# A change to a kernel

A Trainium2 kernel in raw Bass for eight cores. Each change is traced through the code before it is run; then its result is given, and at the end why.

## The inputs

From the reference program:

~~~python
D_MODEL = 2048
BATCH = 4
SEQ = 2048
DEPTH = 1
DEC_BATCH = 128
DEC_SEQ = 4
N_META = 16
CONV_W = 4
D_LRU = D_MODEL
LRU_HEADS = 16
LRU_HEAD_DIM = D_LRU // LRU_HEADS
LRU_C = 8.0
D_SSD = D_MODEL
SSD_HEAD_DIM = 64
SSD_HEADS = D_SSD // SSD_HEAD_DIM
SSD_GROUPS = 4
SSD_STATE = 128
SSD_CHUNK = 128
D_BC = SSD_GROUPS * SSD_STATE
D_CONV_SSD = D_SSD + 2 * D_BC
D_MIX = D_LRU + D_SSD
D_IN_PROJ = 2 * D_LRU + D_SSD + D_CONV_SSD + SSD_HEADS
D_FF = 4 * D_MODEL
EPS = 1e-6
def setup_inputs(seed: int = 0) -> dict:
    key = jax.random.key(seed)
    ks = jax.random.split(key, 32)
    f32 = jnp.float32
    def nrm(k, shape, scale):
        return jax.random.normal(k, shape, f32) * scale
    a0 = jax.random.uniform(ks[10], (DEPTH, D_LRU), f32, 0.9, 0.999)
    s = a0 ** (1.0 / LRU_C)
    lru_lambda = jnp.log(s) - jnp.log1p(-s)
    dt0 = jnp.exp(jax.random.uniform(ks[14], (DEPTH, SSD_HEADS), f32, np.log(1e-3), np.log(1e-1)))
    dt_bias = dt0 + jnp.log(-jnp.expm1(-dt0))
    return {
        "x_prompt": nrm(ks[0], (BATCH, SEQ, D_MODEL), 1.0),
        "x_sample": nrm(ks[1], (DEC_BATCH, DEC_SEQ, D_MODEL), 1.0),
        "state_lru_h": nrm(ks[2], (DEPTH, DEC_BATCH, D_LRU), 0.5),
        "state_lru_conv": nrm(ks[3], (DEPTH, DEC_BATCH, CONV_W - 1, D_LRU), 1.0),
        "state_ssd": nrm(ks[4], (DEPTH, DEC_BATCH, SSD_HEADS, SSD_HEAD_DIM, SSD_STATE), 0.1),
        "state_ssd_conv": nrm(ks[5], (DEPTH, DEC_BATCH, CONV_W - 1, D_CONV_SSD), 1.0),
        "meta_tokens": nrm(ks[6], (N_META, D_MODEL), 1.0),
        "g_mix": 1.0 + nrm(ks[7], (DEPTH, D_MODEL), 0.02),
        "w_in": nrm(ks[8], (DEPTH, D_MODEL, D_IN_PROJ), D_MODEL ** -0.5),
        "conv_lru_w": nrm(ks[9], (DEPTH, CONV_W, D_LRU), CONV_W ** -0.5),
        "conv_lru_b": nrm(ks[11], (DEPTH, D_LRU), 0.02),
        "lru_wa": nrm(ks[12], (DEPTH, LRU_HEADS, LRU_HEAD_DIM, LRU_HEAD_DIM), LRU_HEAD_DIM ** -0.5),
        "lru_ba": nrm(ks[13], (DEPTH, LRU_HEADS, LRU_HEAD_DIM), 0.02),
        "lru_wx": nrm(ks[15], (DEPTH, LRU_HEADS, LRU_HEAD_DIM, LRU_HEAD_DIM), LRU_HEAD_DIM ** -0.5),
        "lru_bx": nrm(ks[16], (DEPTH, LRU_HEADS, LRU_HEAD_DIM), 0.02),
        "lru_lambda": lru_lambda,
        "g_lru_out": 1.0 + nrm(ks[17], (DEPTH, D_LRU), 0.02),
        "conv_ssd_w": nrm(ks[18], (DEPTH, CONV_W, D_CONV_SSD), CONV_W ** -0.5),
        "conv_ssd_b": nrm(ks[19], (DEPTH, D_CONV_SSD), 0.02),
        "dt_bias": dt_bias,
        "a_log": jnp.log(jax.random.uniform(ks[20], (DEPTH, SSD_HEADS), f32, 1.0, 16.0)),
        "d_skip": 1.0 + nrm(ks[21], (DEPTH, SSD_HEADS), 0.1),
        "g_ssd_out": 1.0 + nrm(ks[22], (DEPTH, D_SSD), 0.02),
        "w_out": nrm(ks[23], (DEPTH, D_MIX, D_MODEL), D_MIX ** -0.5),
        "g_mlp": 1.0 + nrm(ks[24], (DEPTH, D_MODEL), 0.02),
        "w_up": nrm(ks[25], (DEPTH, D_MODEL, D_FF), D_MODEL ** -0.5),
        "w_down": nrm(ks[26], (DEPTH, D_FF, D_MODEL), D_FF ** -0.5),
        "g_final": 1.0 + nrm(ks[27], (D_MODEL,), 0.02),
    }
~~~

## The kernel

This version passes the check below. Parts that the changes do not touch are left out, as marked.

~~~python
import numpy as np
import concourse.bass as bass
import concourse.mybir as mybir
from concourse.bass_utils import run_bass_kernel_spmd
from contextlib import ExitStack
F32 = mybir.dt.float32
BF16 = mybir.dt.bfloat16
AF = mybir.ActivationFunctionType
ALU = mybir.AluOpType
MUL, ADD, SUB = ALU.mult, ALU.add, ALU.subtract
D = 2048
NPRE = 1040
# ... lines 13 to 16 left out
C_CSW, C_CSB, C_GSSD, C_DSK, C_DTB, C_ALOG, C_FLAG, C_GFIN, NCOLS = 176, 272, 296, 312, 328, 329, 330, 336, 352
PW, TW = 347, 364
PT = [(0, PW), (PW, PW), (2 * PW, NPRE - 2 * PW)]
MT = [(0, TW), (TW, TW), (2 * TW, TW)]
TT = [(0, TW), (TW, TW), (2 * TW, NU - 2 * TW)]
# ... lines 22 to 27 left out
def round_list(part):
    if part == 0:
        return [(k, 0, t) for k in "PM" for t in ("B", 0, 1)] + [("DP", 0, 0), ("DM", 0, 0)] + \
               [(k, 0, t) for t in (2, 3) for k in "PM"] + [("M", 0, "C")]
    z = [("Z", part - 1, j) for j in range(4)]
    if part < 4:
        return z + [(k, part, t) for t in ("B", 0, 1, 2, 3) for k in "PM"] + [("M", part, "C")]
# ... lines 35 to 37 left out
ROUNDS = [round_list(p) for p in range(6)]
JOBS = [[(key, ti) for key in r for ti in range(3)] for r in ROUNDS]
ORDER = [key for r in ROUNDS for key in r]
HEAD0 = 12
def slab_key(key):
    kind, g, t = key
    return ("x" if kind in "PM" else kind, g, t)
SLAB_ORDER, LAST_USE, CONV_AFTER, CONV_NO, P_NO, M_NO = [], {}, {}, {}, {}, {}
for _i, _key in enumerate(ORDER):
# ... lines 47 to 51 left out
    if _key[0] == "P":
        P_NO[_key] = len(P_NO)
    if _key[0] == "M":
        M_NO[_key] = len(M_NO)
# ... lines 56 to 64 stand in the diff
PRE_N = [None] + [[12 + (11 * c) // 3 for c in range(9)]] * 3 + [[12 + 9 * (c // 2) + 4 * (c % 2) for c in range(9)]]
POST_N = [None] + [[n + 2 for n in PRE_N[1]]] * 3 + [[n + 2 for n in PRE_N[4]]]
SEG_N = [None] + [[9] + [n + 1 for n in PRE_N[p][:-1]] for p in range(1, 5)]
EXP_N = [None] + [[n + (1 - n) % 3 for n in SEG_N[p]] for p in range(1, 5)]
# ... lines 69 to 77 left out
def w_tile(k):
    kind, g, t = SLAB_ORDER[k]
# ... lines 80 to 86 left out
    return {"B": 64 + g, "C": 68 + g}.get(t, 48 + 4 * g + (t if t in (0, 1, 2, 3) else 0))
def ssd_channel(g, t):
    return {"B": 16 + g, "C": 20 + g}.get(t, 4 * g + (t if t in (0, 1, 2, 3) else 0))
# ... lines 90 to 92 left out
    def ev(self, *name):
        self.n += self.step
        self.at[name] = self.n
        return self.handle, self.step
class Waits:
    def __init__(self, engine):
        self.engine, self.seen = engine, {}
    def wait_ge(self, sem, *name):
        if self.engine is None or sem is None:
            return
        value = sem.at[name]
        if self.seen.get(sem, 0) < value:
            self.seen[sem] = value
            self.engine.wait_ge(sem.handle, value)
# ... lines 107 to 120 left out
def build():
    nc = bass.Bass("TRN2", target_bir_lowering=False)
    def din(name, shape, dt=F32):
        return nc.dram_tensor(name, list(shape), dt, kind="ExternalInput").ap()
    def dout(name, shape, dt=F32):
        return nc.dram_tensor(name, list(shape), dt, kind="ExternalOutput").ap()
# ... lines 127 to 153 left out
    with ExitStack() as st:
# ... lines 155 to 164 left out
        PE, AC, DV, PO = sem("pe_done"), sem("act_done"), sem("dve_done"), sem("pool_done")
# ... lines 166 to 185 left out
        def stage(pe, act, dve, pool, sp):
# ... lines 187 to 194 left out
            with nc.Block() as block:
                @block.tensor
                def _(e):
                    pe(e, Waits(e))
                @block.scalar
                def _(e):
                    act(e, Waits(e))
                @block.vector
                def _(e):
                    dve(e, Waits(e))
                @block.gpsimd
                def _(e):
                    pool(e, Waits(e))
                @block.sync
                def _(e):
                    sp(e, Waits(e))
        class Arena:
            def __init__(self):
                self.off = 0
            def alloc(self, shape, dt):
                n = int(np.prod(shape[1:]))
                nb = n * (2 if dt == F32 else 1)
                off = (self.off + 31) // 32 * 32
                assert off + nb <= NAR, ("arena overflow", off, nb)
                v = arena_t[:, off:off + nb]
                if dt == F32:
                    v = v.bitcast(F32)
                if shape[0] < 128:
                    v = v[0:shape[0]]
                if len(shape) == 3:
                    v = v.rearrange("p (a b) -> p a b", a=shape[1])
                elif len(shape) == 4:
                    v = v.rearrange("p (a b c) -> p a b c", a=shape[1], b=shape[2])
                self.off = off + nb
                return v
            def alloc2(self, shape, dt):
                return [self.alloc(shape, dt) for _ in range(2)]
        A = Arena()
        cols = A.alloc([128, NCOLS], F32)
# ... lines 234 to 249 left out
        PH_BASE = A.off
# ... lines 251 to 258 left out
        def const_pool(e, w):
# ... lines 260 to 262 left out
            for name, t_, n in (("idb", ident_b, 128), ("idf", ident_f, 32)):
                e.memset(t_, 1.0).then_inc(*PO.ev(name, 0))
                w.wait_ge(PO, name, 0)
                e.affine_select(out=t_, in_=t_, pattern=[[-1, n]], compare_op=ALU.is_equal, fill=0.0, base=0,
                                channel_multiplier=1).then_inc(*PO.ev(name, 1))
            e.memset(mask, 1.0).then_inc(*PO.ev("mk", 0))
            w.wait_ge(PO, "mk", 0)
            e.affine_select(out=mask, in_=mask, pattern=[[1, 128]], compare_op=ALU.is_ge, fill=0.0, base=0,
                            channel_multiplier=-1).then_inc(*PO.ev("mk", 1))
            e.memset(mask_s, 1.0).then_inc(*PO.ev("ms", 0))
            w.wait_ge(PO, "ms", 0)
            e.affine_select(out=ms3, in_=ms3, pattern=[[4, 16], [1, 4]], compare_op=ALU.is_ge, fill=0.0, base=0,
                            channel_multiplier=-1).then_inc(*PO.ev("ms", 1))
            w.wait_ge(PO, "ms", 1)
            e.affine_select(out=ms3, in_=ms3, pattern=[[-4, 16], [0, 4]], compare_op=ALU.is_ge, fill=0.0, base=0,
                            channel_multiplier=1).then_inc(*PO.ev("ms", 2))
            e.memset(seqmask, 1.0).then_inc(*PO.ev("sq", 0))
            w.wait_ge(PO, "sq", 0)
            e.affine_select(out=seqmask, in_=seqmask, pattern=[[-4, 16]], compare_op=ALU.is_ge, fill=0.0, base=0,
                            channel_multiplier=1).then_inc(*PO.ev("sq", 1))
            w.wait_ge(PO, "sq", 1)
            e.affine_select(out=seqmask, in_=seqmask, pattern=[[4, 16]], compare_op=ALU.is_ge, fill=0.0, base=3,
                            channel_multiplier=-1).then_inc(*PO.ev("sq", 2))
        def const_act(e, w):
            w.wait_ge(C_IN, "cols")
            e.activation(out=cneg, in_=cols[:, C_LAM:C_LAM + 16], func=AF.Exp, scale=-1.0).then_inc(*AC.ev("cn0"))
            e.activation(out=acol, in_=cols[0:32, C_ALOG:C_ALOG + 1], func=AF.Exp).then_inc(*AC.ev("ac0"))
            w.wait_ge(AC, "cn0")
            e.activation(out=cneg, in_=cneg, func=AF.Ln, bias=1.0, scale=1.0).then_inc(*AC.ev("cn1"))
# ... lines 292 to 301 left out
        A.off = PH_BASE
        wsl = [A.alloc([128, 16, 128], BF16) for _ in range(NSLAB)]
        YB = A.off
        ybuf = A.alloc([128, 16, NU], F32)
        MISC = A.off
        A.off = YB
        xnP = A.alloc([128, 16, NPRE], BF16)
        xnM = A.alloc([128, 16, NM], BF16)
        urP = A.alloc2([128, 1044], BF16)
        urM = A.alloc2([128, 1140], BF16)
        dg = A.alloc2([128, 4, 128], BF16)
# ... lines 313 to 316 left out
        MISC_END = A.off
        tailst = A.alloc2([128, 67], F32)
        LB = A.off
        xsP = A.alloc([128, 4, 3 * PW], BF16)
        BsP = A.alloc([128, 3 * PW], BF16)
# ... lines 322 to 327 stand in the diff
        xlm = A.alloc([128, NM], BF16)
        ram, iim, mm = (A.alloc([128, NM], F32) for _ in range(3))
        gl = A.alloc2([128, NU], BF16)
        gw = [A.alloc([128, 2, 128], BF16) for _ in range(3)]
        LRU_SMALL = A.off
        hsfin = A.alloc([128, 16, 16], F32)
# ... lines 334 to 340 stand in the diff
        rs = A.alloc2([128, TW], F32)
        dtw = A.alloc([128, 16, 32], BF16)
        A.off = XB
        dtT, dA, acum = (A.alloc([32, NPRE + NU], F32) for _ in range(3))
# ... lines 345 to 347 left out
        A.off = XB
        Rb = A.alloc([128, 8, 128], F32)
        seg = A.alloc([128, 8, 128], F32)
        Eo = A.alloc2([128, 8, 128], BF16)
        Lm = A.alloc2([128, 8, 128], BF16)
        cbt = A.alloc2([128, 256], BF16)
        xdt = A.alloc2([128, 512], BF16)
        xw = A.alloc2([128, 512], BF16)
# ... lines 356 to 358 left out
        uo = [A.alloc([128, 4, 128], BF16) for _ in range(NUO)]
# ... lines 360 to 364 left out
        CH_END = A.off
# ... lines 366 to 370 left out
        SAMPLES_END = A.off
        A.off = XB
        stb = [A.alloc([128, 16, 128], F32) for _ in range(3)]
        stT = [A.alloc([128, 2048], BF16) for _ in range(3)]
        Bm = A.alloc2([64, 512], BF16)
# ... lines 376 to 378 left out
        assert A.off <= CH_END, (A.off, CH_END)
        A.off = XB
        uS = A.alloc([128, 16, NU], BF16)
        US_END = A.off
        A.off = LB
        uL = A.alloc([128, 16, NU], BF16)
        assert A.off <= LRU_SMALL
        A.off = US_END
        assert US_END <= XB + 3 * 4096 + 3 * 2048
        usq_s = A.alloc([128, 16, 64], BF16)
        rstd_s = A.alloc([128, 4, 64], F32)
        S6 = A.off
        A.off = MISC
# ... lines 392 to 394 left out
        sqf = [A.alloc([128, HNU], F32) for _ in range(NSQ)]
        assert A.off <= MISC_END
        hpT, hbuf = uS, uL
        A.off = S6
        wsl += [A.alloc([128, 16, 128], BF16) for _ in range(NSLAB)]
        rl = A.alloc2([128, NU], F32)
        yt6 = A.alloc2([128, NU], F32)
        xrb = rl + [rstd2]
        sqb = [t[:, 0:HNU].bitcast(BF16) for t in yt6]
        def evac_engine(key):
            return DV if key[0] == "P" and key[1] < 4 else AC
        def bank3(b0, width):
# ... lines 407 to 412 stand in the diff
                return BsP if t == "B" else xsP[:, t, :]
            return Bs[g % 2] if t == "B" else Cs[g % 2] if t == "C" else xs[g % 2][:, t, :]
        def samples_of(u):
            return u[:, 1028:1140].rearrange("p (s j) -> p s j", j=7)
# ... lines 417 to 433 left out
        def pe_job(e, w, key, ti):
            kind = key[0]
            xn, tiles, shift = (xnP, PT, 0) if kind in ("P", "DP") else (xnM, MT, 0) if kind == "M" else (uS, TT, 0) if kind == "O" else (xnM, TT, 4)
# ... lines 437 to 449 left out
            else:
                w.wait_ge(DV, "xn", ti if xn is xnP else 3 + min(2, ti + (1 if shift else 0)))
            ps.wait_free(w, ti)
            ps.hold(ti, evac_engine(key), "ev", *key, 0 if ti < 2 else 1)
            for kc in range(16):
                i = e.matmul(out, lhsT=wt[:, kc, :], rhs=xn[:, kc, c0:c0 + n], start=kc == 0, stop=kc == 15)
            i.then_inc(*PE.ev("L", *key, ti))
        def pe_conv(e, w, key):
            kind, g, t = key
            d = dg[CONV_NO[key] % 2]
            w.wait_ge(PO, "dg", *key)
            w.wait_ge(evac_engine(key), "ev", *key, 1)
            for ti in range(3):
                ps.wait_free(w, 3 + ti)
                ps.hold(3 + ti, AC, "cv", *key)
                bk = ps_all[:, 3 + ti, :]
                if kind == "P":
                    c0, n = PT[ti]
                    u = urP[P_NO[key] % 2]
# ... lines 469 to 474 left out
                if kind == "M" and ti == 2:
                    w.wait_ge(PO, "ux", *key)
                    for k in range(4):
                        i = e.matmul(by_seq(bk[:, n:n + 64]), lhsT=d[:, k, :], rhs=samples_of(u)[:, :, k:k + 4], start=k == 0, stop=k == 3)
            i.then_inc(*PE.ev("cv", *key))
        def pe_gate(e, w, kind, h, which):
            tiles, xl = (PT, xlp) if kind == "P" else (TT, xlm)
            w.wait_ge(GW_IN[h % 3], "gw", h)
            w.wait_ge(AC, "cv", kind, 4, h)
            for ti, (c0, n) in enumerate(tiles):
# ... lines 485 to 509 left out
        def pe_first_b(e, w, g):
            for b, cs in ((3, (1, 2, 3, 4)), (4, (5, 6, 7, 8)), (5, (0,))):
                ps.wait_free(w, b)
                ps.hold(b, AC, "bt9", g, b)
                w.wait_ge(AC, "cv", "P", g, "B")
# ... lines 515 to 518 left out
        def pe_first_x(e, w, g, c):
# ... lines 520 to 523 left out
            w.wait_ge(AC, "cv", "P", g, 3)
# ... lines 525 to 527 left out
        def pe_first_state(e, w, g, c):
# ... lines 529 to 535 left out
            e.matmul(ps_all[:, 5, :], lhsT=Bt9[0:q, c, :], rhs=xw[c % 2][0:q, :], start=c == 0, stop=c == 8).then_inc(*PE.ev("sup", g, c))
# ... lines 537 to 548 left out
        def pe_chunk_pre(e, w, g, c, before):
# ... lines 550 to 555 left out
            if c == 0:
                w.wait_ge(AC, "cv", "M", g, "C")
# ... lines 558 to 587 left out
        def pe_decode(e, w, m):
# ... lines 589 to 592 left out
            if x == 0:
                w.wait_ge(SX_IN[q % 3], "stT", q)
                w.wait_ge(PO, "st", 3)
                for ch in range(16):
                    i = e.matmul(ps_all[:, b, 4 * ch:4 * ch + 4], lhsT=stT[q % 3][:, 128 * ch:128 * ch + 128], rhs=Cs_s[:, ch // 4, 4 * q:4 * q + 4], start=True, stop=True)
            else:
                w.wait_ge(DV, "Bm", q)
                for j in range(4):
                    ch = 4 * (x - 1) + j
                    i = e.matmul(ps_all[:, b, 128 * j:128 * j + 128], lhsT=xw_s[:, 128 * ch:128 * ch + 128], rhs=Bm[q % 2][:, 128 * (x - 1):128 * x], start=True, stop=True)
            i.then_inc(*PE.ev("dec", m))
        def pe_samples_ssq(e, w):
# ... lines 605 to 607 left out
            for ch in range(16):
                i = e.matmul(ps_all[:, 6, 64 * (ch // 4):64 * (ch // 4) + 64], lhsT=ones_b, rhs=usq_s[:, ch, :], start=ch % 4 == 0, stop=ch % 4 == 3)
            i.then_inc(*PE.ev("ussq_s"))
        def pe_lru_ssq(e, w, h):
            w.wait_ge(AC, "sqb", h)
            for ti, (t0, nt) in enumerate(TT):
# ... lines 614 to 618 left out
        def mix_pe(e, w):
            for t in range(3):
                pe_sums(e, w, t, range(16))
            for p in range(6):
                for n, (key, ti) in enumerate(JOBS[p]):
                    pe_job(e, w, key, ti)
# ... lines 625 to 631 stand in the diff
                            pe_gate(e, w, "M", 15, n - 1)
                        if n - 2 in LSQ_N:
                            pe_lru_ssq(e, w, LSQ_N[n - 2])
                    if p in (0, 5):
# ... lines 636 to 639 left out
                    if n in POST_N[p]:
                        pe_chunk_post(e, w, p - 1, POST_N[p].index(n), SSQ_N[p].get(n - 2))
                    if n in PRE_N[p]:
                        pe_chunk_pre(e, w, p - 1, PRE_N[p].index(n), SSQ_N[p].get(n))
# ... lines 644 to 647 left out
                    if p == 4 and n >= HEAD0:
# ... lines 649 to 651 left out
                        if i == 3:
                            pe_conv(e, w, ("P", 4, h))
                        if i in (4, 5):
                            pe_gate(e, w, "P", h, i - 4)
# ... lines 656 to 668 left out
        def act_rstd(e, w, t):
# ... lines 670 to 672 left out
            if t >= 2:
                w.wait_ge(DV, "xn", t - 2)
            e.activation(out=r, in_=ps_all[:, 6 + t % 2, 0:n], func=AF.Ln, bias=epsc[:, 0:1], scale=1.0 / D).then_inc(*AC.ev("ln", t))
            w.wait_ge(AC, "ln", t)
            e.activation(out=r, in_=r, func=AF.Exp, scale=-0.5).then_inc(*AC.ev("rs", t))
        def act_evac(e, w, key, piece):
            kind, g, t = key
            w.wait_ge(PE, "L", *key, 1 + piece)
            if kind == "M":
                u, m = urM[M_NO[key] % 2], M_NO[key]
                if m >= 2:
                    w.wait_ge(PE, "cv", *M_ORDER[m - 2])
                if piece == 0:
                    i = e.copy(out=u[:, 0:2 * TW].rearrange("p (b t) -> p b t", b=2), in_=ps_all[:, 0:2, 0:TW])
                else:
                    e.copy(out=u[:, 2 * TW:1028], in_=ps_all[:, 2, 0:300])
                    e.copy(out=samples_of(u)[:, :, 3:7], in_=by_seq(ps_all[:, 2, 300:364]))
                    if m >= 2:
                        w.wait_ge(TL_OUT[m % 2], "tail", m - 2)
# ... lines 692 to 698 stand in the diff
                    i = e.copy(out=u[:, 3 + 2 * PW:3 + NPRE], in_=ps_all[:, 2, 0:NPRE - 2 * PW])
            elif kind == "O":
                if piece == 0:
                    i = e.copy(out=ybuf[:, t, 0:2 * TW].rearrange("p (b t) -> p b t", b=2), in_=ps_all[:, 0:2, 0:TW])
                else:
                    i = e.copy(out=ybuf[:, t, 2 * TW:NU], in_=ps_all[:, 2, 0:NU - 2 * TW])
            elif kind in "ZG":
                if kind == "Z":
                    dst, func = zs[:, t, :], AF.Silu
                    if g:
                        w.wait_ge(DV, "ya", g - 1, 8)
                        w.wait_ge(PO, "st", g - 1)
# ... lines 711 to 718 left out
            else:
                wd, c0, n = (PW, 0, NPRE) if kind == "DP" else (TW, NPRE, NU)
                w.wait_ge(DV, "xn", 5)
                bias = cols[0:32, C_DTB:C_DTB + 1]
                if piece == 0:
                    i = e.activation(out=dtT[:, c0:c0 + 2 * wd].rearrange("p (b t) -> p b t", b=2), in_=ps_all[0:32, 0:2, 0:wd], func=AF.Exp, bias=bias, scale=1.0)
# ... lines 725 to 730 stand in the diff
            wd = PW if kind == "P" else TW
            if g == 4:
                if kind == "P":
                    dst = xlp
                    if t:
                        w.wait_ge(DV, "q", "P", t - 1)
# ... lines 737 to 740 left out
                e.activation(out=thirds(dst, wd), in_=bank3(3, wd), func=AF.Identity, bias=cols[:, C_CLB + t:C_CLB + t + 1], scale=1.0).then_inc(*AC.ev("cv", *key))
                return
            ch = ssd_channel(g, t)
            if kind == "P" and g:
                w.wait_ge(PE, "sup", g - 1, 8)
            if kind == "M" and g >= 2:
                w.wait_ge(DV, "ya", g - 2, 8)
                w.wait_ge(PO, "st", g - 2)
            e.activation(out=thirds(dst_of(key), wd), in_=bank3(3, wd), func=AF.Silu, bias=cols[:, C_CSB + ch:C_CSB + ch + 1], scale=1.0).then_inc(*AC.ev("cv", *key))
        def act_dt_log(e, w):
            for k in ("DP", "DM"):
                w.wait_ge(AC, "ev", k, 0, 0, 1)
            e.activation(out=dtT, in_=dtT, func=AF.Ln, bias=1.0, scale=1.0).then_inc(*AC.ev("dtl"))
        def act_dt_decay(e, w):
            w.wait_ge(DV, "dbias")
            for c, (c0, q) in enumerate(PCH):
                i = e.activation(out=dA[:, c0:c0 + q], in_=acum[:, c0:c0 + q], func=AF.Exp, bias=dbias[:, c:c + 1], scale=-1.0)
            i.then_inc(*AC.ev("wP"))
            for c in range(8):
                c0 = NPRE + 128 * c
                i = e.activation(out=dA[:, c0:c0 + 128], in_=acum[:, c0:c0 + 128], func=AF.Exp, bias=acum[:, c0 + 127:c0 + 128], scale=-1.0)
            i.then_inc(*AC.ev("wM"))
            e.activation(out=decs, in_=acum[:, NPRE:NPRE + 1024].rearrange("p (c t) -> p c t", c=8)[:, :, 127], func=AF.Exp).then_inc(*AC.ev("decs"))
            c0 = NPRE + SQ0
# ... lines 765 to 800 left out
        def act_chunk_rstd(e, w, g, c):
            w.wait_ge(AC, "ssq", g, c)
            e.activation(out=ssq, in_=ssq, func=AF.Ln, bias=epsc[:, 0:1], scale=1.0 / 512).then_inc(*AC.ev("uln", g, c))
            w.wait_ge(AC, "uln", g, c)
            e.activation(out=ssq, in_=ssq, func=AF.Exp, scale=-0.5).then_inc(*AC.ev("urs", g, c))
# ... lines 806 to 808 left out
        def act_samples_rstd(e, w):
            w.wait_ge(PE, "ussq_s")
            e.activation(out=rstd_s, in_=ps_all[:, 6, 0:256].rearrange("p (g t) -> p g t", g=4), func=AF.Ln, bias=epsc[:, 0:1], scale=1.0 / 512).then_inc(*AC.ev("rs_s", 0))
            w.wait_ge(AC, "rs_s", 0)
            e.activation(out=rstd_s, in_=rstd_s, func=AF.Exp, scale=-0.5).then_inc(*AC.ev("rs_s", 1))
# ... lines 814 to 818 left out
        def act_lru_rstd(e, w):
            w.wait_ge(PE, "lssq", 15)
            e.activation(out=rstdL[:, 0:2 * TW].rearrange("p (b t) -> p b t", b=2), in_=ps_all[:, 3:5, 0:TW], func=AF.Ln, bias=epsc[:, 0:1], scale=1.0 / D)
            e.activation(out=rstdL[:, 2 * TW:NU], in_=ps_all[:, 5, 0:NU - 2 * TW], func=AF.Ln, bias=epsc[:, 0:1], scale=1.0 / D).then_inc(*AC.ev("lnL"))
            w.wait_ge(AC, "lnL")
            e.activation(out=rstdL, in_=rstdL, func=AF.Exp, scale=-0.5).then_inc(*AC.ev("rsL"))
# ... lines 825 to 845 left out
        def act_gate(e, w, kind, h, which):
            n, wd = (NPRE, PW) if kind == "P" else (NU, TW)
            dst = ((rap, iip) if kind == "P" else (ram, iim))[which]
            bias = (hba, hbx)[which][:, h:h + 1]
# ... lines 850 to 852 left out
            e.activation(out=thirds(dst, wd), in_=bank3(3, wd), func=AF.Tanh, bias=bias, scale=0.5).then_inc(*AC.ev("gate", kind, h, which))
        def act_decay(e, w, kind, h):
            r = rap[:, 0:NPRE] if kind == "P" else ram[:, 0:NU]
            w.wait_ge(AC, "gate", kind, h, 0)
            e.activation(out=r, in_=r, func=AF.Exp, bias=hc[:, h:h + 1], scale=hc[:, h:h + 1]).then_inc(*AC.ev("a", kind, h))
        def act_root(e, w, kind, h):
            m = mp[:, 0:NPRE] if kind == "P" else mm[:, 0:NU]
            w.wait_ge(DV, "aa", kind, h)
            e.activation(out=m, in_=m, func=AF.Sqrt, bias=1.0, scale=-1.0).then_inc(*AC.ev("root", kind, h))
        def mix_act(e, w):
# ... lines 863 to 866 left out
            for p in range(6):
                for n, (key, ti) in enumerate(JOBS[p]):
                    if evac_engine(key) is AC and ti:
# ... lines 870 to 882 left out
                        if n in LSQ_N:
                            act_lru_square(e, w, LSQ_N[n])
                        continue
                    if n in RSTD_N[p]:
# ... lines 887 to 893 stand in the diff
                            act_dt_log(e, w)
                        if key == ("M", 0, 3) and ti == 2:
                            act_dt_decay(e, w)
                        continue
                    act_first(e, w, p - 1, n)
                    if n in POST_N[p]:
                        act_chunk_post(e, w, p - 1, POST_N[p].index(n))
                    if n - 1 in POST_N[p][:8]:
                        act_chunk_square(e, w, p - 1, POST_N[p].index(n - 1))
                    if n in PRE_N[p]:
                        act_chunk_pre(e, w, p - 1, PRE_N[p].index(n), SSQ_N[p].get(n))
                    if p == 4 and n == LAST_SSQ_N:
                        act_chunk_ssq(e, w, 3, 7)
                    if p == 4 and n >= HEAD0:
# ... lines 908 to 910 left out
                        if i == 3:
                            act_conv(e, w, ("P", 4, h))
                        if i in (4, 5):
                            act_gate(e, w, "P", h, i - 4)
                        if i == 5:
                            if h:
                                act_decay(e, w, "M", h - 1)
                            act_decay(e, w, "P", h)
                        if i == 8:
# ... lines 920 to 922 left out
                            act_root(e, w, "P", h)
# ... lines 924 to 928 left out
        def dve_xn(e, w, t, kcs):
            c0, n = XT[t]
            dst = xnP if t < 3 else xnM
            for kc in kcs:
                w.wait_ge(AC, "rs", t)
                i = e.scalar_tensor_tensor(out=dst[:, kc, c0:c0 + n], in0=xst[t % 3][:, kc, 0:n], scalar=cols[:, C_GMIX + kc:C_GMIX + kc + 1], in1=rs[t % 2][:, 0:n], op0=MUL, op1=MUL)
                if kc == 15:
                    i.then_inc(*DV.ev("xn", t))
        def dve_evac(e, w, key, piece):
# ... lines 938 to 944 stand in the diff
                i = e.tensor_copy(out=u[:, 3 + 2 * PW:3 + NPRE], in_=ps_all[:, 2, 0:NPRE - 2 * PW])
            i.then_inc(*DV.ev("ev", *key, piece))
        def dve_dt(e, w):
            w.wait_ge(AC, "dtl")
            e.tensor_scalar(out=dA, in0=dtT, scalar1=acol[:, 0:1], scalar2=None, op0=MUL).then_inc(*DV.ev("dA"))
            w.wait_ge(DV, "dA")
            for c0, q in PCH + [(NPRE + 128 * c, 128) for c in range(8)]:
                i = e.tensor_tensor_scan(out=acum[:, c0:c0 + q], data0=ones_f[0:32, 0:q], data1=dA[:, c0:c0 + q], initial=0.0, op0=MUL, op1=ADD)
            c0 = NPRE + SQ0
            a3, d3 = by_seq(acum[:, c0:c0 + 64]), by_seq(dA[:, c0:c0 + 64])
            e.tensor_copy(out=a3[:, :, 0], in_=d3[:, :, 0]).then_inc(*DV.ev("sc", 0))
            for t in range(1, 4):
                w.wait_ge(DV, "sc", t - 1)
                e.tensor_tensor(out=a3[:, :, t], in0=a3[:, :, t - 1], in1=d3[:, :, t], op=ADD).then_inc(*DV.ev("sc", t))
            w.wait_ge(DV, "sc", 3)
            e.tensor_tensor(out=d3, in0=a3[:, :, 3:4].to_broadcast([32, 16, 4]), in1=a3, op=SUB).then_inc(*DV.ev("sd"))
            e.tensor_copy(out=dbias[:, 8:9], in_=acum[:, NPRE - 1:NPRE]).then_inc(*DV.ev("db", 8))
            for c in range(7, -1, -1):
# ... lines 963 to 965 left out
                if c:
                    i = e.tensor_tensor(out=dbias[:, c:c + 1], in0=dbias[:, c + 1:c + 2], in1=last, op=ADD)
                else:
                    i = e.scalar_tensor_tensor(out=dbias[:, 0:1], in0=dbias[:, 1:2], scalar=cols[0:32, C_FLAG:C_FLAG + 1], in1=last, op0=MUL, op1=ADD)
                i.then_inc(*(DV.ev("db", c) if c else DV.ev("dbias")))
        def dve_dt_weights(e, w):
            w.wait_ge(AC, "wP")
            e.tensor_tensor(out=dA[:, 0:16], in0=dA[:, 0:16], in1=dtT[:, 0:16], op=MUL)
            e.scalar_tensor_tensor(out=dA[:, 16:NPRE], in0=dA[:, 16:NPRE], scalar=cols[0:32, C_FLAG:C_FLAG + 1], in1=dtT[:, 16:NPRE], op0=MUL, op1=MUL).then_inc(*DV.ev("wP"))
            w.wait_ge(AC, "wM")
            e.tensor_tensor(out=dA[:, NPRE:NPRE + SQ0], in0=dA[:, NPRE:NPRE + SQ0], in1=dtT[:, NPRE:NPRE + SQ0], op=MUL).then_inc(*DV.ev("wM"))
            w.wait_ge(AC, "wS")
            e.tensor_tensor(out=dA[:, NPRE + SQ0:], in0=dA[:, NPRE + SQ0:], in1=dtT[:, NPRE + SQ0:], op=MUL).then_inc(*DV.ev("wS"))
# ... lines 979 to 990 left out
        def dve_first_x(e, w, g, c):
# ... lines 992 to 994 left out
            if c >= 2:
                w.wait_ge(PE, "sup", g, c - 2)
# ... lines 997 to 1004 left out
        def dve_first(e, w, g, n):
            for c in {4: (0, 1), 5: (2, 3), 6: (4, 5), 7: (6, 7), 8: (8,)}.get(n, ()):
                dve_first_x(e, w, g, c)
            if n == 9:
                w.wait_ge(PE, "sup", g, 8)
# ... lines 1010 to 1056 left out
        def dve_chunk_post(e, w, g, c):
# ... lines 1058 to 1060 left out
            if c < 8:
                w.wait_ge(PE, "su", g, c)
                w.wait_ge(DV, "hd", g, c)
                e.tensor_tensor(out=hT, in0=hT, in1=ps_all[:, 7, :], op=ADD).then_inc(*DV.ev("h", g, c))
# ... lines 1065 to 1098 left out
        def dve_decode(e, w, m):
# ... lines 1100 to 1113 left out
            for j in range(4):
                ch = 4 * (x - 1) + j
# ... lines 1116 to 1124 left out
        def dve_samples(e, w):
# ... lines 1126 to 1128 left out
            e.tensor_tensor(out=yo, in0=yo, in1=ysum, op=ADD).then_inc(*DV.ev("ys", 1))
            w.wait_ge(DV, "ys", 1)
            w.wait_ge(PO, "st", 3)
# ... lines 1132 to 1135 left out
        def dve_q(e, w, kind, h):
            x, r, i_, m = lru(kind)
            w.wait_ge(AC, "gate", kind, h, 1)
            e.scalar_tensor_tensor(out=i_, in0=i_, scalar=1.0, in1=x, op0=ADD, op1=MUL).then_inc(*DV.ev("q", kind, h))
# ... lines 1140 to 1153 left out
        def dve_scan(e, w, kind, h):
            x, r, i_, m = lru(kind)
            w.wait_ge(DV, "bt", kind, h)
            if kind == "P":
                e.tensor_tensor_scan(out=m, data0=r, data1=m, initial=0.0, op0=MUL, op1=ADD).then_inc(*DV.ev("scan", "P", h))
                w.wait_ge(DV, "scan", "P", h)
                e.tensor_tensor(out=tmpc[:, h:h + 1], in0=m[:, NPRE - 1:NPRE], in1=m[:, 15:16], op=SUB).then_inc(*DV.ev("hd", h))
                w.wait_ge(DV, "hd", h)
                e.scalar_tensor_tensor(out=h0col[:, h:h + 1], in0=tmpc[:, h:h + 1], scalar=fcol, in1=m[:, 15:16], op0=MUL, op1=ADD).then_inc(*DV.ev("hs", "P", h))
# ... lines 1163 to 1169 left out
            e.tensor_tensor(out=m0, in0=m0, in1=tmp16, op=ADD).then_inc(*DV.ev("s1", h))
            e.memset(r0, 0.0).then_inc(*DV.ev("s2", h))
            w.wait_ge(DV, "s2", h)
            w.wait_ge(DV, "hs", "P", h)
            e.tensor_tensor_scan(out=m, data0=r, data1=m, initial=h0col[:, h:h + 1], op0=MUL, op1=ADD).then_inc(*DV.ev("scan", "M", h))
# ... lines 1175 to 1181 left out
        def mix_dve(e, w):
            for t in range(2):
                e.memset(urP[t][:, 0:3], 0.0)
            for t in range(3):
                dve_xn(e, w, t, range(16))
            for p in range(5):
                for n, (key, ti) in enumerate(JOBS[p]):
                    if evac_engine(key) is DV and ti:
# ... lines 1190 to 1203 left out
                    if n in POST_N[p]:
                        dve_chunk_post(e, w, p - 1, POST_N[p].index(n))
                    if n in PRE_N[p]:
                        dve_chunk_pre(e, w, p - 1, PRE_N[p].index(n))
                    if n in RSTD_N[p]:
                        dve_chunk_norm(e, w, *RSTD_N[p][n])
                    if n in SEG_N[p]:
                        dve_seg(e, w, p - 1, SEG_N[p].index(n))
                    if p == 4 and n >= HEAD0:
# ... lines 1213 to 1224 left out
                        if i == 2 and h:
                            dve_bt(e, w, "P", h - 1)
                        if i == 3 and h:
                            dve_scan(e, w, "P", h - 1)
                            dve_q(e, w, "M", h - 1)
                        if i == 6:
                            dve_q(e, w, "P", h)
                            if h:
                                dve_aa(e, w, "M", h - 1)
                            dve_aa(e, w, "P", h)
# ... lines 1235 to 1237 left out
            dve_bt(e, w, "P", 15)
            dve_scan(e, w, "P", 15)
# ... lines 1240 to 1249 left out
            kind, g, t = SLAB_ORDER[k]
            src = w_out[t, :, 2048:4096] if kind == "O" else w_in[w_tile(k)]
            e.dma_start(out=wsl[k % NSLAB], in_=src.rearrange("p (k n) -> p k n", k=16)).then_inc(*W_IN[k % NSLAB].ev("wi", k))
        def pool_diag(e, w, key):
# ... lines 1254 to 1264 stand in the diff
            if m >= 2:
                w.wait_ge(PE, "cv", *M_ORDER[m - 2])
            if g == 4:
                w.wait_ge(LC_IN, "lc")
                src = lcT[:, t, :]
            else:
                w.wait_ge(SC_IN, "sc")
                src = scT[:, ssd_channel(g, t), :]
            e.tensor_copy(out=samples_of(urM[m % 2])[:, :, 0:3], in_=src.rearrange("p (s j) -> p s j", j=3)).then_inc(*PO.ev("ux", *key))
        def pool_stash(e, w, g):
            w.wait_ge(AC, "ev", "Z", g, 3, 1)
            w.wait_ge(AC, "cv", "M", g, "C")
            e.tensor_copy(out=zs_s[:, 4 * g:4 * g + 4, :], in_=zs[:, :, SQ0:NU])
            e.tensor_copy(out=Cs_s[:, g, :], in_=Cs[g % 2][:, SQ0:NU]).then_inc(*PO.ev("st", g))
# ... lines 1279 to 1288 left out
        def chunks_done(w):
            w.wait_ge(DV, "ya", 3, 8)
            w.wait_ge(PO, "st", 3)
            w.wait_ge(PH_OUT, "pssd", 3)
            for m in (29, 30, 31):
                w.wait_ge(UO_OUT[m % NUO], "uo", m)
        def mix_pool(e, w):
            e.dma_start(out=dtw, in_=w_dt.rearrange("p (k n) -> p k n", k=16)).then_inc(*DW_IN.ev("dtw"))
            for k in range(NSLAB):
                pool_slab(e, w, k)
# ... lines 1299 to 1311 stand in the diff
                        for h in range(3):
                            pool_gate_w(e, w, h)
                    if 1 <= p <= 4 and n == 12:
                        pool_stash(e, w, p - 1)
                    if p == 4 and n >= HEAD0:
                        h, i = (n - HEAD0) // 9, (n - HEAD0) % 9
                        if i == 0:
                            pool_diag(e, w, ("P", 4, h))
                        if i == 5:
                            pool_diag(e, w, ("M", 4, h))
# ... lines 1322 to 1329 left out
        def sp_x(e, w, t):
# ... lines 1331 to 1333 left out
            if t >= 3:
                w.wait_ge(DV, "xn", t - 3)
            for c in range(4):
                e.dma_start(out=xst[t % 3][:, 4 * c:4 * c + 4, 0:wd], in_=src[:, 4 * c * wd:(4 * c + 4) * wd].rearrange("p (k t) -> p k t", k=4)).then_inc(*X_IN[(t % 3) * 4 + c].ev("x", t, c))
        def sp_tail(e, w, key):
# ... lines 1339 to 1341 left out
            e.dma_start(out=o_tail[t if g == 4 else 16 + ssd_channel(g, t)], in_=tailst[m % 2]).then_inc(*TL_OUT[m % 2].ev("tail", m))
        def sp_dt(e, w):
            w.wait_ge(DV, "sd")
            e.dma_start(out=ac_dram, in_=acum[:, NPRE:NPRE + NU]).then_inc(*AC_OUT.ev("ac"))
# ... lines 1346 to 1380 left out
        def mix_sp(e, w):
            for t in range(6):
                sp_x(e, w, t)
            for p in range(5):
                for n, (key, ti) in enumerate(JOBS[p]):
# ... lines 1386 to 1528 left out
        def s6_act(e, w):
# ... lines 1530 to 1538 left out
            for f in range(16):
                w.wait_ge(DV, "ya", f)
                e.activation(out=hpT[:, f, :], in_=ybuf[:, f, :], func=AF.Identity, scale=cols[:, C_GMLP + f:C_GMLP + f + 1]).then_inc(*AC.ev("hp", f))
# ... lines 1542 to 1552 left out
            for f in range(16):
# ... lines 1554 to 1558 left out
                e.activation(out=ybuf[:, f, :], in_=ybuf[:, f, :], func=AF.Identity, scale=cols[:, C_GFIN + f:C_GFIN + f + 1]).then_inc(*AC.ev("yg", f))
# ... lines 1560 to 1564 left out
            e.activation(out=rl[0], in_=rl[0], func=AF.Exp, scale=-0.5).then_inc(*AC.ev("frstd"))
        def s6_dve(e, w):
            def add_squares(f, src, half, whole):
                if f == 0:
                    return
                for x in range(2):
# ... lines 1571 to 1577 left out
                    e.tensor_tensor(out=a, in0=a, in1=sqf[n % NSQ], op=ADD).then_inc(*DV.ev(half, f, x))
                DV.at[whole, f] = DV.at[half, f, 1]
            for f in range(16):
                w.wait_ge(Y_IN[f % 3], "xr", f)
                w.wait_ge(AC, "ev", "O", 5, f, 1)
                e.tensor_tensor(out=ybuf[:, f, :], in0=ybuf[:, f, :], in1=xrb[f % 3], op=ADD).then_inc(*DV.ev("xa", f))
# ... lines 1584 to 1591 left out
                e.tensor_tensor(out=ybuf[:, f, :], in0=ybuf[:, f, :], in1=yt6[f % 2], op=ADD).then_inc(*DV.ev("ya", f))
# ... lines 1593 to 1595 left out
            for c in range(4):
                for j in range(16):
# ... lines 1598 to 1600 left out
                    if c == 0 and j in (2, 3, 4):
                        t0, nt = TT[j - 2]
                        w.wait_ge(PE, "ms", j - 2)
                        e.tensor_scalar(out=rstd2[:, t0:t0 + nt], in0=ps_all[:, 6 + (j - 2) % 2, 0:nt], scalar1=1.0 / D, scalar2=EPS, op0=MUL, op1=ADD).then_inc(*DV.ev("ms", j - 2))
# ... lines 1605 to 1608 left out
                for f in range(16):
# ... lines 1610 to 1620 left out
                    e.tensor_tensor(out=ybuf[:, f, :], in0=ybuf[:, f, :], in1=yt6[n % 2], op=ADD).then_inc(*DV.ev("y", c, f))
# ... lines 1622 to 1677 left out
    cols = np.zeros((128, NCOLS), np.float32)
# ... lines 1679 to 1751 left out
~~~

## The check

Each version is built for the chip and then run in the instruction-level simulator with its race detector on. The run must end, and the outputs must be finite and agree with the reference within bounds. A version can fail by a data race, a semaphore race, a deadlock, NaN or inf, wrong values, a read of memory that it has not written, or a refusal by the build. The simulator fills memory that was never written with NaN and refuses most reads of bytes that still belong to an earlier tile.

## Change 1, to the kernel above

~~~diff
--- before.py
+++ after.py
@@ -56,9 +56,11 @@
     if _key[0] in "PM" and _key[1] < 4:
         CONV_AFTER[ORDER[_i + 1]] = _key
 CONVS = [CONV_AFTER[k] for k in ORDER if k in CONV_AFTER] + [(k, 4, h) for h in range(16) for k in "PM"]
-CONV_NO = {k: i for i, k in enumerate(CONVS)}
 P_ORDER, M_ORDER = list(P_NO), list(M_NO)
 SLAB_NO = {k: i for i, k in enumerate(SLAB_ORDER)}
+POOL_CONVS = [k for k in CONVS if k[0] == "P" and 1 <= k[1] < 4]
+PE_CONVS = [k for k in CONVS if k not in POOL_CONVS]
+CONV_NO = {k: i for i, k in enumerate(PE_CONVS)}
 LOAD_AFTER = {}
 for _k in range(NSLAB, len(SLAB_ORDER)):
     LOAD_AFTER.setdefault(LAST_USE[SLAB_ORDER[_k - NSLAB]], []).append(_k)
@@ -322,6 +324,8 @@
         Bt9 = A.alloc([128, 9, 128], BF16)
         xs, Bs, Cs = [A.alloc([128, 4, NM], BF16)], [A.alloc([128, NM], BF16)], [A.alloc([128, NM], BF16)]
         LB_END = A.off
+        pcv = A.alloc2([128, NPRE + 1], F32)
+        PCV_END = A.off
         A.off = LB
         xlp = A.alloc([128, 3 * PW], BF16)
         rap, iip, mp = (A.alloc([128, 3 * PW], F32) for _ in range(3))
@@ -334,7 +338,7 @@
         h0T = A.alloc([128, 16, 16], F32)
         tmp16 = A.alloc([128, 16], F32)
         lcT = A.alloc([128, 16, 48], BF16)
-        XB = max(A.off, LB_END)
+        XB = max(A.off, PCV_END)
         A.off = LB_END
         xst = [A.alloc([128, 16, TW], F32) for _ in range(3)]
         xsq = [A.alloc([128, TW], F32) for _ in range(4)]
@@ -407,6 +411,8 @@
             return ps_all[:, b0:b0 + 3, 0:width]
         def thirds(ap, width):
             return ap[:, 0:3 * width].rearrange("p (b t) -> p b t", b=3)
+        def on_pool(key):
+            return key[0] == "P" and 1 <= key[1] < 4
         def dst_of(key):
             kind, g, t = key
             if kind == "P":
@@ -625,7 +631,7 @@
                     if p == 0:
                         for t, kc in SQ_N.get(n, ()):
                             pe_sums(e, w, t, [kc])
-                    if ti == 2 and key in CONV_AFTER:
+                    if ti == 2 and key in CONV_AFTER and not on_pool(CONV_AFTER[key]):
                         pe_conv(e, w, CONV_AFTER[key])
                     if p == 5:
                         if n in (1, 2):
@@ -692,7 +698,7 @@
                     i = e.copy(out=tailst[m % 2], in_=ps_all[:, 2, 297:364])
             elif kind == "P":
                 u, m = urP[P_NO[key] % 2], P_NO[key]
-                w.wait_ge(PE, "cv", *P_ORDER[m - 2])
+                w.wait_ge(PO if on_pool(P_ORDER[m - 2]) else PE, "cv", *P_ORDER[m - 2])
                 if piece == 0:
                     i = e.copy(out=u[:, 3:3 + 2 * PW].rearrange("p (b t) -> p b t", b=2), in_=ps_all[:, 0:2, 0:PW])
                 else:
@@ -725,6 +731,12 @@
                 else:
                     i = e.activation(out=dtT[:, c0 + 2 * wd:c0 + n], in_=ps_all[0:32, 2, 0:n - 2 * wd], func=AF.Exp, bias=bias, scale=1.0)
             i.then_inc(*AC.ev("ev", *key, piece))
+        def act_pool_conv(e, w, key):
+            kind, g, t = key
+            ch = ssd_channel(g, t)
+            w.wait_ge(PO, "cv", *key)
+            w.wait_ge(PE, "sup", g - 1, 8)
+            e.activation(out=dst_of(key)[:, 0:NPRE], in_=pcv[POOL_CONVS.index(key) % 2][:, 0:NPRE], func=AF.Silu, bias=cols[:, C_CSB + ch:C_CSB + ch + 1], scale=1.0).then_inc(*AC.ev("cv", *key))
         def act_conv(e, w, key):
             kind, g, t = key
             w.wait_ge(PE, "cv", *key)
@@ -887,7 +899,9 @@
                         act_chunk_rstd(e, w, *RSTD_N[p][n])
                     if p and n in EXP_N[p]:
                         act_chunk_exp(e, w, p - 1, EXP_N[p].index(n))
-                    if ti == 2 and key in CONV_AFTER:
+                    if ti == 2 and key in CONV_AFTER and not on_pool(CONV_AFTER[key]):
+                        if p and on_pool(ORDER[ORDER.index(CONV_AFTER[key]) - 1]):
+                            act_pool_conv(e, w, ORDER[ORDER.index(CONV_AFTER[key]) - 1])
                         act_conv(e, w, CONV_AFTER[key])
                     if p == 0:
                         if key == ("DM", 0, 0) and ti == 2:
@@ -938,7 +952,7 @@
             u, m = urP[P_NO[key] % 2], P_NO[key]
             w.wait_ge(PE, "L", *key, 1 + piece)
             if m >= 2:
-                w.wait_ge(PE, "cv", *P_ORDER[m - 2])
+                w.wait_ge(PO if on_pool(P_ORDER[m - 2]) else PE, "cv", *P_ORDER[m - 2])
             if piece == 0:
                 i = e.tensor_copy(out=u[:, 3:3 + 2 * PW].rearrange("p (b t) -> p b t", b=2), in_=ps_all[:, 0:2, 0:PW])
             else:
@@ -1254,11 +1268,25 @@
             kind, g, t = key
             c = CONV_NO[key]
             if c >= 2:
-                w.wait_ge(PE, "cv", *CONVS[c - 2])
+                w.wait_ge(PE, "cv", *PE_CONVS[c - 2])
             for k in range(4):
                 col = C_CLW + 16 * k + t if g == 4 else C_CSW + 24 * k + ssd_channel(g, t)
                 i = e.tensor_scalar(out=dg[c % 2][:, k, :], in0=ident_b, scalar1=cols[:, col:col + 1], scalar2=None, op0=MUL)
             i.then_inc(*PO.ev("dg", *key))
+        def pool_conv(e, w, key):
+            kind, g, t = key
+            c = POOL_CONVS.index(key)
+            u, out = urP[P_NO[key] % 2], pcv[c % 2][:, 0:NPRE]
+            ch = ssd_channel(g, t)
+            w.wait_ge(DV, "xn", 5)
+            w.wait_ge(evac_engine(key), "ev", *key, 1)
+            if c >= 2:
+                w.wait_ge(AC, "cv", *POOL_CONVS[c - 2])
+            tap = lambda k: cols[:, C_CSW + 24 * k + ch:C_CSW + 24 * k + ch + 1]
+            e.tensor_scalar(out=out, in0=u[:, 0:NPRE], scalar1=tap(0), scalar2=None, op0=MUL).then_inc(*PO.ev("tap", 0, *key))
+            for k in range(1, 4):
+                w.wait_ge(PO, "tap", k - 1, *key)
+                e.scalar_tensor_tensor(out=out, in0=u[:, k:k + NPRE], scalar=tap(k), in1=out, op0=MUL, op1=ADD).then_inc(*(PO.ev("tap", k, *key) if k < 3 else PO.ev("cv", *key)))
         def pool_ext(e, w, key):
             kind, g, t = key
             m = M_NO[key]
@@ -1299,13 +1327,15 @@
             e.dma_start(out=scT, in_=st_sc).then_inc(*SC_IN.ev("sc"))
             for p in range(6):
                 for n, (key, ti) in enumerate(JOBS[p]):
-                    if ti == 0 and key in CONV_AFTER:
+                    if ti == 0 and key in CONV_AFTER and not on_pool(CONV_AFTER[key]):
                         pool_diag(e, w, CONV_AFTER[key])
                     if ti == 0 and key[0] == "M":
                         pool_ext(e, w, key)
                     if ti == 2:
                         for k in LOAD_AFTER.get(key, ()):
                             pool_slab(e, w, k)
+                    if ti == 2 and on_pool(key):
+                        pool_conv(e, w, key)
                     if p == 1 and n == 15:
                         w.wait_ge(DV, "xn", 5)
                         e.dma_start(out=lcT, in_=st_lc).then_inc(*LC_IN.ev("lc"))
~~~

### Trace

1. Hunks in order.
   - Tables: `CONV_NO` now numbers `PE_CONVS`; `POOL_CONVS` holds the P keys of groups 1 to 3 (15 keys).
   - Arena: `pcv`, two fp32 tiles of 1041 columns after `LB_END`; `XB = max(A.off, PCV_END)`.
   - `on_pool` predicate.
   - PE: no `pe_conv` for those keys.
   - ACT and DVE evacuation of `urP`: the reuse wait moves from PE to PO for those keys.
   - ACT: new `act_pool_conv`, called ahead of the M conv that follows.
   - Pool: `pool_diag` ring over `PE_CONVS`; new `pool_conv` (one `tensor_scalar`, three `scalar_tensor_tensor`); the loop calls it at `ti == 2`.

2. Space, in 2-byte units from LB's aligned start, with NM = 1092 and NU = 1088 (from `TW` = 364 and `urM`'s 1028 + 112). xsP ends 4164; BsP 4192 to 5233; Bt9 5248 to 6400; xs to 10768; Bs 10784 to 11876; Cs 11904 to 12996 = `LB_END`. `pcv[0]` is 13024 to 15106, `pcv[1]` 15136 to 17218 = `PCV_END`. The LRU view: xlp to 1041, rap 1056 to 3138, iip 3168 to 5250, mp 5280 to 7362, xlm 7392 to 8484, ram 8512 to 10696, iim 10720 to 12904, mm 12928 to 15112, gl 15136 to 16224 and 16224 to 17312, gw 17312 to 18080. Then come hsfin, h0T, tmp16 and lcT, so `A.off` exceeds 17218 and `XB` keeps its value. Nothing after XB moves, so there is no new arena pressure.

3. Who shares pcv's bytes? `xst[0]` (11648 units from `LB_END`), mm and gl. gw, lcT and h0T, which can be loaded as early as part 1, start at 17312 and lie clear of 17218.
   - xst: `xst[0]` serves t = 0 and t = 3. Its last DVE read is in xn 3, and `pool_conv` has `w.wait_ge(DV, "xn", 5)`. The square reads feed the sums, then `rs`, then xn. Ordered.
   - mm and gl: is a part-4 write ahead of the last pcv read? That read is `act_pool_conv` of ("P",3,3), at job ("M",3,"C"). gl is written in part 4, where each G evacuation waits for PE "L" of its job, and PE has by then waited for AC "cv" of ("P",3,3) in `pe_first_x`. DVE touches mm after waits on ACT "gate" events, also later on ACT. Closed.

4. Pool ring. Order for group 1: B (c=0), 0 (1), 1 (2), 2 (3), 3 (4). `if c >= 2: w.wait_ge(AC, "cv", *POOL_CONVS[c - 2])` makes c=2 wait for ACT's read of c=0. ACT issues that read at job ("P",1,0) ti 2, while Pool reaches c=2 at ("P",1,1) ti 2. For group 2, c=5 (B) waits for c=3, ("P",1,2), issued at ("P",1,3) ti 2. Both lie earlier in the job order.

5. Does `act_pool_conv` get called for each of the 15? `CONV_AFTER[("P",g,0)]` is ("M",g,"B"), and the ORDER entry before that is ("P",g,"B"). The same holds for 0, 1 and 2. At ("M",g,"C"), `CONV_AFTER` gives ("M",g,3), preceded by ("P",g,3). At the next Z the value is ("M",g,"C"), preceded by ("M",g,3), which is not on Pool. So each key is called exactly once, never twice. In part 1, the Z0 call finds ("M",0,"C") preceded by ("M",0,3): no call.

6. Could this stop? Pool at ("P",g,t) ti 2 waits on DV "ev" piece 1 of the same key. DVE's evacuation waits on PE "L" of that job and on PO "cv" two P keys back. ACT waits on PO "cv" of ("P",g,t) only at the next P key's ti 2. PE's M conv waits on "dg", which Pool issues at the next P key's ti 0, after `pool_conv` of ("P",g,t) and before that of ("P",g,t+1). In the loop, the slab loads at ti 2 stand before the call of `pool_conv`. Middle trip, g=2, t=1: Pool issues conv(P,2,1), ext(M,2,1), slabs, diag(M,2,1), conv(P,2,2); each needs only the same job or an earlier one. The wait on PE "sup" g-1, 8 stood in `act_conv`; it now falls three jobs later than before, still after the first-state work of the part. No cycle appears in the printed lines.

7. The `urP` slots. P number m uses slot m % 2. ("P",1,"B") is m=5 and waits for m=3, ("P",0,2), on PE. ("P",1,1), m=7, waits for m=5 on PO. ("P",4,0), m=20, waits for m=18, ("P",3,2), on PO through the changed line in `act_evac`. The DVE line has the same form. "cv" is posted by tap 3, which waited for tap 2, and so back to tap 0, so every read of u is over. WAR closed.

8. The dg ring. `pool_diag` takes `c = CONV_NO[key]` and waits for `PE_CONVS[c - 2]`; `pe_conv` picks `dg[CONV_NO[key] % 2]` from the same numbering. Across the border, ("P",4,0) follows ("M",3,"C") in `PE_CONVS`, and its c-2 is ("M",3,3). Agreed. The `ps.hold` on banks 3 to 5 goes away with the removed `pe_conv`, and so does the ACT read of those banks: `act_pool_conv` reads SBUF only. GpSimd touches no PSUM, a requirement of the Trainium skill's "PSUM — Partial Sum Buffer".

9. Values. Tap k reads `u[:, k:k + NPRE]`: the last column is 3 + 1040 = 1043 of 1044, all evacuated, and 0:3 is the zero memset. Weight column `C_CSW + 24 * k + ch` matches `pool_diag`'s, in fp32 rather than through a bf16 diagonal, so no accuracy is lost. Bias and Silu are those of `act_conv`. ACT now writes 1040 columns where `thirds` wrote 1041; column 1040 of xsP and BsP lies past NPRE and was written in group 0 anyway. Is any output column left unwritten? 0:NPRE is covered, so no.

10. Same-engine ordering on Pool. `out` is both in1 and out, and the skill's "GPSIMD Engine Reference" warns that consecutive Pool instructions do not order the cores. `w.wait_ge(PO, "tap", k - 1, *key)` stands before each later tap, on the same partitions. The first tap overwrites pcv only after the AC wait. Closed.

11. Readers of the results. `pe_first_b` waits AC "cv" P g B and `pe_first_x` waits AC "cv" P g 3. Both names are still posted by ACT, in the order B, 0, 1, 2, 3, so 3 implies the rest. The overwrite of xsP and BsP still waits for "sup" g-1, 8. A remaining wait in left-out lines on PE "cv" for a Pool key cannot be seen; every printed one is changed.

12. Legality. `tensor_scalar` on gpsimd with a [P,1] fp32 column is used by `pool_diag`. `scalar_tensor_tensor` on gpsimd is new in the printed lines; its operands are SBUF, bf16 and fp32, with an fp32 scalar column. The Trainium skill does not say whether this instruction is allowed on GpSimd. This stays open as the main build risk, with no line showing a refusal.

13. Weighing. No race, cycle, stale read or index error was found. The riskiest new access is pcv lying over `xst[0]` and later mm and gl; `w.wait_ge(DV, "xn", 5)` closes the first and the waits named in step 3 the second. A refusal of the Pool `scalar_tensor_tensor` is what remains. The forecast is that the version passes.

Verdict before the run: it passes the check (chance of passing: 77 in 100).

### Result

The version was refused by the build.

~~~text
ValueError: I-22601: Engine Pool is invalid for TensorScalarPtr instruction. Must be DVE. A scalar_tensor_tensor runs only on the Vector engine (DVE), and the compiler refuses the program. Use nc.vector.scalar_tensor_tensor
  line 209, in _: pool(e, Waits(e))
  line 1692, in pool_program: mix_pool(e, w)
  line 1338, in mix_pool: pool_conv(e, w, key)
  line 1289, in pool_conv: e.scalar_tensor_tensor(out=out, in0=u[:, k:k + NPRE], scalar=tap(k), in1=out, op0=MUL, op1=ADD).then_inc(*(PO.ev("tap", k, *key) if k < 3 else PO.ev("cv", *key)))
~~~

## Trying a fix

Step 12 named this risk: I-22601 refuses line 1289's `scalar_tensor_tensor` on Pool, which runs only on DVE. A repair that keeps the convolutions on Pool needs a Pool multiply, a Pool add and product space. The other `pcv` tile serves once ACT has read it, so the wait becomes `c - 1`.

~~~diff
--- before.py
+++ after.py
@@ -1277,15 +1277,17 @@
             kind, g, t = key
             c = POOL_CONVS.index(key)
-            u, out = urP[P_NO[key] % 2], pcv[c % 2][:, 0:NPRE]
+            u, out, prod = urP[P_NO[key] % 2], pcv[c % 2][:, 0:NPRE], pcv[(c + 1) % 2][:, 0:NPRE]
             ch = ssd_channel(g, t)
             w.wait_ge(DV, "xn", 5)
             w.wait_ge(evac_engine(key), "ev", *key, 1)
-            if c >= 2:
-                w.wait_ge(AC, "cv", *POOL_CONVS[c - 2])
+            if c:
+                w.wait_ge(AC, "cv", *POOL_CONVS[c - 1])
             tap = lambda k: cols[:, C_CSW + 24 * k + ch:C_CSW + 24 * k + ch + 1]
             e.tensor_scalar(out=out, in0=u[:, 0:NPRE], scalar1=tap(0), scalar2=None, op0=MUL).then_inc(*PO.ev("tap", 0, *key))
             for k in range(1, 4):
                 w.wait_ge(PO, "tap", k - 1, *key)
-                e.scalar_tensor_tensor(out=out, in0=u[:, k:k + NPRE], scalar=tap(k), in1=out, op0=MUL, op1=ADD).then_inc(*(PO.ev("tap", k, *key) if k < 3 else PO.ev("cv", *key)))
+                e.tensor_scalar(out=prod, in0=u[:, k:k + NPRE], scalar1=tap(k), scalar2=None, op0=MUL).then_inc(*PO.ev("prod", k, *key))
+                w.wait_ge(PO, "prod", k, *key)
+                e.tensor_tensor(out=out, in0=out, in1=prod, op=ADD).then_inc(*(PO.ev("tap", k, *key) if k < 3 else PO.ev("cv", *key)))
         def pool_ext(e, w, key):
             kind, g, t = key
~~~

Multiply and add are separate Pool instructions, each behind a wait, and no arena space is added. ACT's read of the previous key now precedes any reuse of its tile. That read stands at the same job's ti 2 or earlier and needs only the previous convolution, so no cycle shows. The remaining risk is a fault hidden by the refusal, such as a left-out wait on PE "cv" for a Pool key; a pass is more likely. Chance of passing: 72 in 100.

The patched version passed the check.

The run confirms that the Pool multiply and add build and that the check passes; the patched version was not run on a chip. The patch cures the fault and keeps the convolutions on Pool. Each one after the first now starts only after ACT's read of the previous key, so that overlap is given up. Tap 0 writes the other tile, so the wait on `c - 1` could stand before the first product, with `c - 2` kept before tap 0 and a wait for PO "cv" of `c - 1` added there, since that convolution used the tile for its products; no run tested this. "needs only the previous convolution" is false: `act_pool_conv` also waits for PE "sup" of `g - 1`.

## Why change 1 failed

The deciding rule comes from the message: a `scalar_tensor_tensor`, here a fused multiply and add with a per-partition scalar, is an instruction of the Vector engine, and the build refuses it on any handle of Pool. Before the change no such request arose. PE formed these convolutions as matmuls with the diagonals, and Pool only built the diagonals in `pool_diag` with `tensor_scalar`, a form that Pool takes.

On a chip. The build refuses this version, so no program exists and nothing reaches a chip.

The trace in hindsight. Step 12 reached the right place, but the risk was weighed too lightly. It called `scalar_tensor_tensor` on gpsimd "new in the printed lines" and "the main build risk", then let it stay open, and step 13 forecast a pass. SBUF operands and an fp32 scalar column, which step 12 lists, do not make the instruction legal on Pool. In the printed kernel every `scalar_tensor_tensor` stands in a `dve_` function, while Pool compute uses `memset`, `affine_select`, `tensor_copy` and `tensor_scalar`. That pattern pointed to the limit without proving it.

Step 3's list of who shares pcv's bytes is incomplete. `uL` is allocated from LB and takes 16 × 1088 = 17408 units, so it covers both pcv tiles; the lines that use it as `uL` are left out. Step 6 says that ACT waits on PO "cv" of ("P",g,t) at the next P key, which is false for t = 3: as step 5 found, that call stands at ("M",g,"C"). The diagonal of ("M",g,3) is likewise issued at ("M",g,"C"), and not at a P key. Step 6 also lets DVE's evacuation wait on PO "cv" two P keys back for every key, but ("P",1,"B") and ("P",1,0) wait on PE, since the keys before them are of group 0. In step 9 the last column read has index 3 + 1039 = 1042; 1043 is the end of the slice. None of these bears on the refusal.

The refused version never ran, so its race and cycle findings in steps 3 to 11 were not tested as they stand. The patched version passed with a tighter reuse wait than the one in step 4, and so does not prove that step's `c - 2` ring.

To carry over. When a change moves arithmetic to Pool, check each instruction kind against those the kernel already issues on that engine; a fused `scalar_tensor_tensor` is refused there, while `tensor_scalar` followed by `tensor_tensor` built and passed.
